# A change to a kernel

A Trainium2 kernel in Tile. Each change is traced through the code before it is run; then its result is given, and at the end why.

## The inputs

From the reference program:

~~~python
D_MODEL = 1024
BATCH = 1
SEQ = 256
DEPTH = 1
N_MEM = 256
NORM_EPS = 1e-6
NEG_INF = -1e30
MIX_WIDTH = D_MODEL
MOBA_WIDTH = MIX_WIDTH // 2
RET_WIDTH = MIX_WIDTH - MOBA_WIDTH
MOBA_HEAD_DIM = 64
MOBA_HEADS = MOBA_WIDTH // MOBA_HEAD_DIM
MOBA_BLOCK = 256
MOBA_TOPK = 3
MOBA_Q_BLOCK = 32
ROPE_THETA = 500000.0
ROPE_DIM = MOBA_HEAD_DIM // 4
RET_HEADS = 4
RET_V_DIM = RET_WIDTH // RET_HEADS
RET_QK_DIM = RET_V_DIM // 2
RET_CHUNK = 128
RET_THETA = 10000.0
CROSS_HEADS = 4
CROSS_HEAD_DIM = D_MODEL // CROSS_HEADS
D_FF = -(-8 * D_MODEL // (3 * 256)) * 256
W_MQ = MOBA_WIDTH
W_MK = MOBA_WIDTH
W_MV = MOBA_WIDTH
W_RQ = RET_HEADS * RET_QK_DIM
W_RK = RET_HEADS * RET_QK_DIM
W_RV = RET_WIDTH
W_RG = RET_WIDTH
IN_PROJ_WIDTH = W_MQ + W_MK + W_MV + W_RQ + W_RK + W_RV + W_RG
kernel_name = "hymba_moba_retnet_sandwich_layer"
_drawn_inputs = setup_inputs
def setup_inputs(seed: int = 0) -> dict:
    key = jax.random.key(seed)
    ks = jax.random.split(key, 16)
    def w(k, shape, fan_in):
        return jax.random.normal(k, shape, jnp.float32) * (fan_in ** -0.5)
    def gain(k):
        return 1.0 + 0.05 * jax.random.normal(k, (DEPTH, D_MODEL), jnp.float32)
    return {
        "x": jax.random.normal(ks[0], (BATCH, SEQ, D_MODEL), jnp.float32),
        "mem": jax.random.normal(ks[1], (BATCH, N_MEM, D_MODEL), jnp.float32),
        "g_pre_mix": gain(ks[2]),
        "w_in": w(ks[3], (DEPTH, D_MODEL, IN_PROJ_WIDTH), D_MODEL),
        "w_out": w(ks[4], (DEPTH, MIX_WIDTH, D_MODEL), MIX_WIDTH),
        "g_post_mix": gain(ks[5]),
        "g_pre_cross": gain(ks[6]),
        "g_mem": gain(ks[7]),
        "w_cq": w(ks[8], (DEPTH, D_MODEL, D_MODEL), D_MODEL),
        "w_ckv": w(ks[9], (DEPTH, D_MODEL, 2 * D_MODEL), D_MODEL),
        "w_co": w(ks[10], (DEPTH, D_MODEL, D_MODEL), D_MODEL),
        "g_post_cross": gain(ks[11]),
        "g_pre_ffn": gain(ks[12]),
        "w_gate_up": w(ks[13], (DEPTH, D_MODEL, 2 * D_FF), D_MODEL),
        "w_down": w(ks[14], (DEPTH, D_FF, D_MODEL), D_FF),
        "g_post_ffn": gain(ks[15]),
    }
def setup_inputs(seed=0):
    import zlib
    import numpy as np
    out = dict(_drawn_inputs(seed))
    spreads = {}
    factors = {}
    for name, (base, spread) in spreads.items():
        noise = np.random.default_rng([zlib.crc32(name.encode()), seed]).standard_normal(out[name].shape)
        drawn = base * np.exp(spread * noise) if base else spread * noise
        out[name] = __import__('jax').numpy.asarray(drawn.astype(out[name].dtype))
    for name, factor in factors.items():
        out[name] = (out[name] * factor).astype(out[name].dtype)
    return out
~~~

## The kernel

This version passes the check below. Parts that the changes do not touch are left out, as marked.

~~~python
from contextlib import ExitStack
import concourse.bass as bass
import concourse.tile as tile
from concourse import mybir
from concourse._compat import with_exitstack
F32 = mybir.dt.float32
F32R = mybir.dt.float32r
BF16 = mybir.dt.bfloat16
AF = mybir.ActivationFunctionType
ALU = mybir.AluOpType
AX = mybir.AxisListType
P = 128
D = 1024
EPS = 1e-6
# ... lines 15 to 22 stand in the diff
ON_CHIP = (3, 4, 2, 1)
# ... lines 24 to 30 stand in the diff
ROW_TILES = tuple(int(what[1:]) for what in USE if what[0] == "r")
ROWS_AT = FFN_Q
SEVEN_AT = ROWS_AT + 2 * len(ROW_TILES)
DOWN_AT = SEVEN_AT + 8 * len(SEVEN)
WAIT = {
    "cpb0": 2, "cpb1": 1, "cpv0": 7, "cpv1": 1, "cu0": 3, "cu1": 4, "ex_c0": 2, "ex_c1": 1, "ex_m00": 0,
    "ex_m10": 0, "ex_m11": 5, "f0_0": 8, "f0_1": 5, "g_add": 1, "g_silu": 5, "gate0": 3, "gate1": 6,
    "gp1": 5, "gp2": 0, "k_add": 0, "k_hl": 3, "lag": 2, "ret": 9, "low": 6, "mq": 0, "mb": 0, "mrow": 4, "ms": 21, "mst": 5,
# ... lines 39 to 42 left out
    "xs": 11, "fg0": 4, "fg1": 0, "xw_cross0": 4, "xw_cross1": 3, "xw_mix0": 4, "xw_mix1": 0,
# ... lines 44 to 48 left out
def tile_hybrid_layer(
    ctx: ExitStack,
# ... lines 51 to 55 left out
    gpost: bass.AP,
    consts: bass.AP,
    weights: bass.AP,
    out: bass.AP,
):
# ... lines 61 to 68 stand in the diff
    pt4 = ctx.enter_context(tc.tile_pool(name="pt4", bufs=3))
    actp = ctx.enter_context(tc.tile_pool(name="actp", bufs=1))
    sm = ctx.enter_context(tc.tile_pool(name="sm", bufs=12))
    psS = ctx.enter_context(tc.tile_pool(name="psS", bufs=1, space=bass.MemoryType.PSUM))
    psB = ctx.enter_context(tc.tile_pool(name="psB", bufs=1, space=bass.MemoryType.PSUM))
    psC = ctx.enter_context(tc.tile_pool(name="psC", bufs=1, space=bass.MemoryType.PSUM))
    def tok(t):
        return slice(t * P, (t + 1) * P)
    def tmp2k(name):
        return t2k.tile([P, 512], F32, tag="t2k", name=name)
# ... lines 79 to 81 left out
    def accS(name, slot=None):
# ... lines 83 to 86 left out
    def accB(name, slot=None):
# ... lines 88 to 100 left out
    x_sb = cpool.tile([P, 2, D], F32, tag="x", name="x_sb")
    junk = cpool.tile([P, D], BF16, tag="junk", name="junk")
# ... lines 103 to 108 left out
    T = {}
    rstd = {}
    emitted = set()
    def need(*keys):
        missing = [k for k in keys if k not in emitted]
        assert not missing, missing
# ... lines 115 to 175 stand in the diff
            if plus is not None:
                nc.vector.tensor_tensor(out=raw, in0=raw, in1=sums[(g, plus)][:, part, :], op=ALU.add)
            if more is not None:
# ... lines 179 to 186 stand in the diff
            nc.vector.tensor_scalar(v[:, :n], ss0, EPS, None, op0=ALU.add)
        else:
            nc.vector.tensor_scalar(v[:, :n], ss0, ss1, EPS, op0=ALU.add, op1=ALU.add)
        r = cpool.tile([P, 8], F32, tag=f"r_{key}", name=f"r_{key}")
        nc.gpsimd.tensor_tensor(out=r[:, :n], in0=v[:, :n], in1=mhalf[:, :n], op=ALU.pow)
        rstd[key] = r
        return r
    def mean_square(dst, src, n):
        nc.scalar.activation(junk[:, :n], src, AF.Square, scale=1.0 / 32.0, accum_out=dst)
    def gain_split(name, g, src, k):
        dst, cols = T[name], slice(0, 256)
        emitted.update(((name, k, 0), (name, k, 1)))
        nc.scalar.activation(dst[:, 0, k, cols], src, AF.Copy, scale=gp[:, g, k:k + 1])
        nc.vector.scalar_tensor_tensor(dst[:, 1, k, cols], src, gp[:, g, k:k + 1], dst[:, 0, k, cols].bitcast(F32),
                                       op0=ALU.mult, op1=ALU.subtract)
    def split4(name, k0, t, c, n=4):
        dst = T[name][:, 0] if name == "fT" else T[name]
        nc.scalar.activation(dst[:, 0, k0:k0 + n, tok(t)], c[:, :n, :], AF.Copy)
        nc.vector.tensor_tensor(out=dst[:, 1, k0:k0 + n, tok(t)], in0=c[:, :n, :],
                                in1=dst[:, 0, k0:k0 + n, tok(t)].bitcast(F32), op=ALU.subtract)
        emitted.update((name, k, t) for k in range(k0, k0 + n))
    def evac(dst, acc, r):
        nc.scalar.activation(dst, acc, AF.Copy, scale=r)
    def row_rms(key):
# ... lines 211 to 214 left out
        nc.scalar.activation(T[f"R_{key}"], c[:, 0:2, :].rearrange("p t k -> p (t k)"), AF.Copy)
    active = []
    step_no = [0]
    resumed = [0]
    def spawn(gen, wait=0):
        active.append([step_no[0] + wait, gen])
    def run_side():
        for item in list(active):
            while item[0] <= step_no[0]:
                resumed[0] += 1
                try:
                    item[0] = step_no[0] + next(item[1])
                except StopIteration:
                    active.remove(item)
                    break
    def moba_qk(kind, t, acc):
        nat = tmp2k(f"nat_{kind}{t}")
        evac(nat, acc, rstd[f"x{t}"][:, 0:1])
        v = nat.rearrange("p (h d) -> p h d", h=8)
        tmp = tmp2k(f"rt_{kind}{t}")
# ... lines 235 to 242 left out
        nc.vector.tensor_tensor(out=v[:, :, 0:16], in0=rc, in1=rt, op=ALU.add)
        yield WAIT[f"rope_{kind}{t}"]
        c = accC(f"c_{kind}{t}")
        for j in range(4):
            nc.tensor.transpose(c[:, j, :], nat[:, j * P:(j + 1) * P], ident)
        nc.scalar.activation(T[f"{kind}T"][:, :, tok(t)], c, AF.Copy)
        emitted.add(f"{kind}{t}")
    def softmax_unit(key, n, keys, scale, fill, row=None, finish=None, after=None):
        hn = n // 2
        s = T.get(f"s_{key}") or [accS(f"s_{key}{b}") for b in range(2)]
# ... lines 253 to 255 left out
        sums = small(f"sum_{key}")
        rs = small(f"rs_{key}")
        p = p4.tile([P, D], F32, tag="p4", name=f"p_{key}")
# ... lines 259 to 292 left out
    def masked_banks(t, g):
# ... lines 294 to 297 left out
        one, two = [s.rearrange("p (h k) -> p h k", k=keys) for s in T[f"s_m{t}{g}"]]
# ... lines 299 to 301 left out
    def moba_unit(t, g, after=None):
# ... lines 303 to 343 left out
    def ret_qk(t, acc):
# ... lines 345 to 360 left out
        nc.scalar.activation(T["rkT"][:, :, tok(t)], c[:, 2:4, :], AF.Copy)
        emitted.add(f"rqk{t}")
    def ret_scores():
        need("rqk0", "rqk1")
        for kb in range(2):
# ... lines 366 to 368 left out
            for j in range(2):
                for e in range(2):
                    rows = slice(64 * e, 64 * e + 64)
                    nc.tensor.matmul(s[e][:, j * n:(j + 1) * n], T["rkT"][rows, j, tok(kb)],
                                     T["rqT"][rows, j, kb * P:256], start=True, stop=True)
            for e in range(2):
                if kb == 0 or e == 0:
                    buf = tmp2k(f"ra{kb}{e}")
# ... lines 377 to 382 left out
    def ret_out(t):
        need("rv0", f"rv{t}")
        o = accS(f"ro{t}")
        v = T["rv"]
        for h in range(4):
            dst = o[:, h * P:(h + 1) * P]
            nc.tensor.matmul(dst, T[f"ra0{h % 2}"][:, h // 2, tok(t)], v[:, 0, h * P:(h + 1) * P], start=True, stop=(t == 0),
                             skip_group_check=True)
            if t == 1:
                nc.tensor.matmul(dst, T[f"ra1{h % 2}"][:, h // 2, :], v[:, 1, h * P:(h + 1) * P], start=False, stop=True,
# ... lines 393 to 398 left out
        on = tmp2k(f"on{t}")
# ... lines 400 to 404 left out
    def ret_gate(t, acc):
        sg = tmp2k(f"rsg{t}")
        nc.scalar.activation(sg, acc, AF.Silu, scale=rstd[f"x{t}"][:, 0:1])
        on = T[f"ron{t}"]
# ... lines 409 to 415 left out
    sums_x = {}
    def load_gpost(i, wait=0):
        if wait:
            yield wait
        g = cpool.tile([P, D], F32, tag="gpost", name=f"gpost{i}")
        nc.sync.dma_start(g, gpost[i:i + 1, :].to_broadcast([P, D]))
        T["gpost"] = g
        yield 0
    def post_half(stage, t, half, acc):
        key = f"{stage}{t}"
        if key not in posts:
# ... lines 427 to 429 left out
        cg[half] = tmp2k(f"cg_{key}{half}")
        nc.vector.tensor_tensor(out=cg[half], in0=acc, in1=T["gpost"][:, half * 512:(half + 1) * 512], op=ALU.mult)
    def post_add(stage, t):
        ss, cg = posts.pop(f"{stage}{t}")
        r = inv_rms(f"p_{stage}{t}", ss[:, 0:1], ss[:, 1:2])
        for half in range(2):
            xs = x_sb[:, t, half * 512:(half + 1) * 512]
            nc.vector.scalar_tensor_tensor(xs, cg[half], r[:, 0:1], xs, op0=ALU.mult, op1=ALU.add)
    def post_and_pre(stage, t, g, dst_name, key):
        post_add(stage, t)
        yield WAIT[f"xa_{stage}{t}"]
        ss = small(f"ssx_{stage}{t}")
# ... lines 442 to 453 stand in the diff
                k = half * 4 + j
                nc.tensor.transpose(a[:, j * P:(j + 1) * P], src[:, k * P:(k + 1) * P], ident)
            for j in range(4):
                k = half * 4 + j
                nc.scalar.activation(dst[:, 0, k, tok(t)], a[:, j * P:(j + 1) * P], AF.Copy, scale=gp[:, g, k:k + 1])
            for j in range(4):
                k = half * 4 + j
# ... lines 461 to 467 stand in the diff
        if stage == "cross" and t == 1 and SEVEN:
            spawn(token_sums(), WAIT["ts"])
    def keep_tokens(t, half, g, a):
        for j in range(4):
            k = half * 4 + j
            if k % 2 == 0 and t == 0:
                sums_x[k // 2] = tmp2k(f"xs{k // 2}")
            nc.scalar.activation(sums_x[k // 2][:, (k % 2) * 256 + t * P:(k % 2) * 256 + t * P + P],
                                 a[:, j * P:(j + 1) * P], AF.Copy, scale=gp[:, g, k:k + 1])
        emitted.add(("xs", half, t))
        yield 0
    def tri(dst, a, b, start, stop):
        nc.tensor.matmul(dst, a[0], b[0], start=start, stop=False, skip_group_check=True)
        nc.tensor.matmul(dst, a[0], b[1], start=False, stop=False, skip_group_check=True)
        nc.tensor.matmul(dst, a[1], b[0], start=False, stop=stop, skip_group_check=True)
    def hi_lo(hi, lo, src):
        nc.scalar.activation(hi, src, AF.Copy)
        nc.vector.tensor_tensor(out=lo, in0=src, in1=hi.bitcast(F32), op=ALU.subtract)
    def half_tiles(name):
        return [pt4.tile([P, 4, 256], F32R, tag="pt4", name=f"{name}{i}") for i in range(2)]
    def cross_unit(t):
        def fill(s):
            qh, ql, kh, kl = T["cqh"], T["cql"], T["ckh"], T["ckl"]
            for h in range(4):
                for kk in range(2):
                    k = 2 * h + kk
                    tri(s[h // 2][:, (h % 2) * 256:(h % 2 + 1) * 256],
                        (qh[:, k, tok(t)], ql[k // 4][:, k % 4, tok(t)]), (kh[:, k, :], kl[:, k, :]), kk == 0, kk == 1)
                if h == 1:
                    yield WAIT[f"sc_c{t}"]
            emitted.add(f"cs{t}")
        def finish(b, src):
            if "pth" not in T:
                need("cs0", "cs1")
                T["pth"] = actp.tile([P, 8, 256], F32R, tag="ret", name="pth")
                T["ptl"] = half_tiles("ptl")
            hi_lo(T["pth"][:, 4 * b:4 * b + 4, tok(t)], T["ptl"][b][:, :, tok(t)], src)
            emitted.add(f"pc{t}{b}")
        return softmax_unit(f"c{t}", 4, 256, 0.0625, fill, rstd[f"x1{t}"], finish)
    def cross_pv(hp):
        need(f"pc0{hp}", f"pc1{hp}")
        for pair in range(2):
            a = accS(f"co{hp}{pair}").rearrange("p (j q) -> p j q", j=2)
            k0 = 4 * hp + 2 * pair
            h = k0 // 2
            for i in range(2):
                n = slice((k0 + i) * P, (k0 + i + 1) * P)
                for mb in range(2):
                    tri(a[:, i, :], (T["cvh"][:, mb, n], T["cvl"][:, mb, n]),
                        (T["pth"][:, 2 * h + mb, :], T["ptl"][hp][:, 2 * pair + mb, :]), mb == 0, mb == 1)
            hi_lo(T["oT"][:, 0, k0:k0 + 2, :], T["oT"][:, 1, k0:k0 + 2, :], a)
            emitted.update(("oT", k0 + i, t) for i in range(2) for t in range(2))
            if pair == 0:
                yield WAIT[f"cpb{hp}"]
    def ffn_gate_T(i, acc):
        buf = tmp2k(f"sg{i}")
        T[f"sg{i}"] = buf
        sg = buf[:, 0:256]
        nc.scalar.activation(sg, acc[:, 256:512], AF.Copy)
        yield WAIT["g_add"]
        nc.vector.tensor_tensor(out=sg, in0=acc[:, 0:256], in1=sg, op=ALU.add)
        yield WAIT["g_silu"]
        nc.scalar.activation(sg, sg, AF.Silu)
        emitted.add(f"sg{i}")
    def ffn_up_T(i, acc):
        buf = T.pop(f"sg{i}")
        f = buf[:, 256:512]
        nc.scalar.activation(f, acc[:, 256:512], AF.Copy)
        yield WAIT["u_add"]
        nc.vector.tensor_tensor(out=f, in0=acc[:, 0:256], in1=f, op=ALU.add)
        yield WAIT["u_mul"]
        need(f"sg{i}")
# ... lines 540 to 543 left out
        dst = T["f5"] if i >= 20 else T["fT"][:, (i // 4) % 2]
        hi_lo(dst[:, 0, i % 4, :], dst[:, 1, i % 4, :], f)
        emitted.update(("fT", i, t) for t in range(2))
        if i < 20:
            emitted.difference_update(("fT", i - 8, t) for t in range(2))
    def token_sums():
# ... lines 550 to 558 stand in the diff
                                    op=ALU.subtract)
            nc.vector.tensor_tensor(out=c[:, 256:384], in0=c[:, 128:256], in1=x[:, 0:P], op=ALU.subtract)
            nc.vector.tensor_tensor(out=c[:, 384:512], in0=c[:, 256:384], in1=x[:, 256:384], op=ALU.add)
            yield WAIT["ts0"]
            hi_lo(T["comb"][i][:, 0].rearrange("p c m -> p (c m)"), T["comb"][i][:, 1].rearrange("p c m -> p (c m)"), c)
            emitted.add(f"comb{i}")
            yield WAIT["ts1"]
    def token_operand(m, i):
        plain_k = {1: (2 * i, 0), 2: (2 * i + 1, 0), 4: (2 * i + 1, 1)}
        if m in plain_k:
            k, t = plain_k[m]
            return T["x2T"][:, 0, k, tok(t)], T["x2T"][:, 1, k, tok(t)]
        need(f"comb{i}")
        c = {7: 0, 5: 1, 6: 2, 3: 3}[m]
        return T["comb"][i][:, 0, c, :], T["comb"][i][:, 1, c, :]
    def f_store(g, t, f):
# ... lines 575 to 577 left out
        dst = T["fT"][:, g % 2]
        nc.scalar.activation(dst[:, 0, :, tok(t)], c, AF.Copy)
        nc.vector.tensor_tensor(out=dst[:, 1, :, tok(t)], in0=c, in1=dst[:, 0, :, tok(t)].bitcast(F32), op=ALU.subtract)
        emitted.update(("fT", 4 * g + i, t) for i in range(4))
        emitted.difference_update(("fT", 4 * g - 8 + i, t) for i in range(4))
    parts = {}
    def seven_done(g, m, acc):
        if m == 1:
            accs[(g, "Z")] = home_bank(g, "Z")
            nc.scalar.activation(accs[(g, "Z")], acc, AF.Copy)
        elif m in (5, 6):
            parts[(g, m)] = tmp2k(f"s{m}_{g}")
            nc.scalar.activation(parts[(g, m)], acc, AF.Copy)
        elif m == 2:
            parts[(g, 1)] = tmp2k(f"s1_{g}")
            nc.scalar.activation(parts[(g, 1)], acc, AF.Silu)
            emitted.add(("silu", g))
        elif m == 3:
            need(("silu", g))
            f = parts[(g, 6)]
            nc.vector.tensor_tensor(out=f, in0=acc, in1=f, op=ALU.subtract)
            nc.vector.tensor_tensor(out=f, in0=f, in1=parts[(g, 1)], op=ALU.mult)
            yield WAIT["s_t0"]
            f_store(g, 0, f)
        elif m == 7:
            nc.vector.tensor_tensor(out=parts[(g, 5)], in0=parts[(g, 5)], in1=acc, op=ALU.subtract)
        else:
            sg = tmp2k(f"sg1_{g}")
            nc.scalar.activation(sg, acc, AF.Silu)
            yield WAIT["s_mul"]
            nc.vector.tensor_tensor(out=sg, in0=parts[(g, 5)], in1=sg, op=ALU.mult)
# ... lines 609 to 611 left out
    def final(t, n):
        nc.sync.dma_start(out[tok(t), n], x_sb[:, t, n])
    def in_done(chunk, t, acc):
# ... lines 615 to 623 left out
        elif chunk == 3:
            evac(T["rv"][:, t, :], acc, rstd[f"x{t}"][:, 0:1])
            emitted.add(f"rv{t}")
# ... lines 627 to 631 left out
        else:
            evac(T["mv"][:, t, :], acc, rstd[f"x{t}"][:, 0:1])
            emitted.add(f"mv{t}")
# ... lines 635 to 674 left out
    def co_done(c, t, acc):
        post_half("cross", t, c, acc)
        if c == 1:
            spawn(post_and_pre("cross", t, 3, "x2T", "x2"))
            if t == 1:
                spawn(load_gpost(2, WAIT["gp2"]))
    def down_done(half, acc):
# ... lines 682 to 684 left out
        ss, cg = posts.pop("ffn0")
        mean_square(ss[:, 1:2], acc, 512)
        r = inv_rms("p_ffn0", ss[:, 0:1], ss[:, 1:2])
        cg[1] = tmp2k("cg_ffn01")
        nc.vector.tensor_tensor(out=cg[1], in0=acc, in1=T["gpost"][:, 512:1024], op=ALU.mult)
        for h in range(2):
            xs = x_sb[:, 0, h * 512:(h + 1) * 512]
            nc.vector.scalar_tensor_tensor(xs, cg[h], r[:, 0:1], xs, op0=ALU.mult, op1=ALU.add)
        for a, b in zip(FIRST_OUT, FIRST_OUT[1:]):
            final(0, slice(a, b))
    ends = []
    def last_done(a, b, src):
        if not ends:
            T["cg"] = p4.tile([P, D], F32, tag="p4", name="cg_ffn1")
            T["ss"] = small("ss_ffn1")
        ends.append(a)
# ... lines 701 to 705 left out
        if n == 2:
            T["ss_sum"] = small("ss_sum")
            nc.vector.tensor_tensor(out=T["ss_sum"][:, 0:1], in0=ss[:, 0:1], in1=ss[:, 1:2], op=ALU.add)
        if n == 3:
            for a, b in zip(LAST_OUT, LAST_OUT[1:]):
                xs = x_sb[:, 1, a:b]
                nc.vector.scalar_tensor_tensor(xs, cg[:, a:b], r[:, 0:1], xs, op0=ALU.mult, op1=ALU.add)
                final(1, slice(a, b))
    steps = []
    nq = [0]
    def col_steps(order, tiles, done, st, skip=0):
        count, seen = {}, {}
        for c, _ in order:
            count[c] = count.get(c, 0) + 1
        base = nq[0]
        nq[0] += len(order)
        seqs = [(i, t) for ts in tiles for i in range(len(order)) for t in ts]
        for i, t in seqs:
            c, kp = order[i]
            s = seen.get((c, t), 0)
# ... lines 726 to 728 left out
            steps.append(("col", base + i, t, st, kp, (c, t), s == 0, s + 1 == count[c], done))
    def row_steps(tiles, done, st):
        for i in tiles:
            for half in range(2):
                steps.append(("row", nq[0], half, st, i, done))
            nq[0] += 1
# ... lines 735 to 742 left out
    early = [(c, kp) for kp in range(4) for c in (0, 1)]
    for q in range(EARLY):
        for c in range(2):
            steps.append(("first", q, c))
            if q == 0 and c == 0:
                steps.append(("none", 0))
    col_steps(early, both, in_done, "xT", EARLY)
    for c in range(2, 6):
        col_steps(plain([c]), both, in_done, "xT")
    mark("out")
    for c in range(2):
        col_steps([(c, kp) for kp in (2, 3, 0, 1)], both, out_done, "mixT")
    mark("k")
    row_steps(range(8), k_done, "memT")
    mark("cq")
    row_steps(range(8), cq_done, "x1T")
# ... lines 759 to 764 stand in the diff
        return ffn_up_T(i - 100, acc) if i >= 100 else ffn_gate_T(i, acc)
    def add(q_item):
        items.append(q_item)
        return len(items) - 1
    def seven_items(g, w0):
        b = {"11": w0, "12": w0 + 2, "21": w0 + 4, "22": w0 + 6}
        one, two, three = HOMES[g][:3]
        held = HOMES[g][3] if three else None
        here = g in ON_CHIP
        plus = {1: three if held == "12" else None, 5: two if here else None, 6: three if held == "21" else None,
                3: three if held == "12" else None}
        more = {1: "12", 5: "22", 6: "21", 3: "12"}
        chain = {m: (kind, w, home, plus.get(m), None if plus.get(m) else more.get(m))
                 for m, kind, w, home in ((1, "first", "11", one), (3, "first", "22", two), (5, "sum", None, one),
                                          (6, "sum", None, one), (7, "sum", None, two), (4, "sum", None, one))}
        if held == "21":
            chain[2] = ("first", "21", three, None, None)
        if held == "12":
            for part in range(2):
                beside[(g, one, part)] = (three, b["12"] + part)
        made = {(2, part): ("w", b["21"] + part) for part in range(2)}
        for m, (kind, source, home, plus, more) in chain.items():
            for part in range(2):
                made[(m, part)] = (kind, b[source] + part if source else None, g, home, part, plus,
                                   None if more is None else b[more] + part, m)
        return made
    def seven_step(g, m, part, q):
        acc = {1: "X", 6: "X", 7: "X", 4: "X", 2: "Z", 5: "Y", 3: "Y"}[m]
        begin = part == 0 and m in (1, 5)
        steps.append(("seven", q, g, m, part, acc, begin))
    place = {}
    made = {g: seven_items(g, SEVEN_AT + 8 * n) for n, g in enumerate(SEVEN)}
    for what in SPLIT + [f"d{k}" for k in DOWN_END]:
        if what[0] == "r":
            w = ROWS_AT + 2 * ROW_TILES.index(int(what[1:]))
            place[what] = [add(("w", w + up)) for up in range(2)]
        elif what[0] == "d":
            place[what] = add(("w", DOWN_AT + int(what[1:])))
        else:
            place[what] = [add(made[int(what[0])][(int(what[2]), part)]) for part in range(2)]
    for what in USE:
        if what[0] == "r":
            for up in range(2):
                for half in range(2):
                    steps.append(("row", place[what][up], half, "x2T", int(what[1:]) + 100 * up, gu_done))
        elif what[0] == "d":
            k = int(what[1:])
            for t in range(2):
                steps.append(("down", place[what], t, k // 4, k % 4, (0, 1)))
        else:
            for part in range(2):
                seven_step(int(what[0]), int(what[2]), part, place[what][part])
    blocks = [(place[f"d{k}"], k) for k in DOWN_END]
    for q, k in blocks:
        steps.append(("down", q, 0, k // 4, k % 4, (0, 1)))
    for half, piece in ((1, (0, 256)), (0, (0, 512)), (1, (256, 512))):
        for q, k in blocks:
            steps.append(("down", q, 1, k // 4, k % 4, (half,), piece))
    NQ = len(items)
    for tag in ("qv", "kT", "ret"):
        used = [q for q, item in enumerate(items) if item[0] != "w" and tag in (item[3], item[5])]
        kept[tag] = used[0], used[-1]
    loads, last_read = {}, {}
    for q, item in enumerate(items):
        if item[0] == "w":
            continue
        kind, w, g, home, part, plus = item[:6]
        if kind == "first":
            firsts[q] = [(g, home, part, w)]
            if (g, home, part) in beside:
                firsts[q].append((g, beside[(g, home, part)][0], part, beside[(g, home, part)][1]))
            for key in firsts[q]:
                loads.setdefault(key[:2], []).append(key)
        for h in (home, plus):
            if h:
                last_read[(g, h)] = q
    if HOME_LOADS != "early":
        for home in ("kT", "qv", "ret"):
            users = [key for key in loads if key[1] == home]
            for a, b in zip(users, users[1:]):
                follows[b] = a
                released.setdefault(last_read[a], []).extend(sorted(loads[b], key=lambda k: k[2]))
    last_use, first_use = {}, {}
    for i, s in enumerate(steps):
        last_use[s[1]] = i
        first_use.setdefault(s[1], i)
    due = {NQ: len(steps)}
    for q in reversed(range(NQ)):
        due[q] = min(first_use[q], due[q + 1] - 1)
    after = {}
    for q, item in enumerate(items):
# ... lines 856 to 863 stand in the diff
    warm = accC("warm").rearrange("p j k -> p (j k)")
    def one(n):
        return nc.const_aps.tensor(1.0, [P, n], BF16)
    for _ in range(WARM):
        nc.tensor.matmul(warm, one(P), one(512), start=True, stop=True)
    qv = actp.tile([P, 2048], F32, tag="qv", name="qv")
    T["qT"] = qv[:, 0:1024].rearrange("p (j m) -> p j m", j=4)
    T["mv"] = qv[:, 1024:2048].rearrange("p (t d) -> p t d", t=2)
    kr = actp.tile([P, 2048], F32, tag="kT", name="kr")
    T["kT"] = kr[:, 0:1024].rearrange("p (j m) -> p j m", j=4)
    T["rqT"] = kr[:, 1024:1536].rearrange("p (j m) -> p j m", j=2)
    T["rkT"] = kr[:, 1536:2048].rearrange("p (j m) -> p j m", j=2)
    rvd = actp.tile([P, 2048], F32, tag="ret", name="rvd")
    T["rv"] = rvd[:, 0:1024].rearrange("p (t d) -> p t d", t=2)
# ... lines 878 to 895 stand in the diff
    def mem_stats():
        mn = []
        for t in range(2):
            m = pt4.tile([P, D], F32, tag="pt4", name=f"memn{t}")
            nc.sync.dma_start(m, mem[tok(t), :])
            mn.append(m)
# ... lines 902 to 904 left out
        for t in range(2):
            ss = small(f"ss_mem{t}")
            mean_square(ss[:, 0:1], mn[t], D)
# ... lines 908 to 910 left out
    def x_load():
        for t in range(2):
            nc.sync.dma_start(x_sb[:, t, :], x[tok(t), :])
        nc.sync.dma_start(cst[:, :C_DEC], consts[:, :C_DEC])
        yield 0
    def x_stats():
        for t in range(2):
            ss = small(f"ss_x{t}")
            mean_square(ss[:, 0:1], x_sb[:, t, :], D)
            inv_rms(f"x{t}", ss[:, 0:1])
        yield 0
    def mem_split():
        mr = [p4.tile([P, 4, 256], F32, tag="p4", name=f"mr{i}") for i in range(2)]
        for i in range(2):
            nc.sync.dma_start(mr[i], memT[:, 4 * i:4 * i + 4, :])
        yield 4
        st_tile("memT", "stA")
# ... lines 928 to 951 stand in the diff
        if i == starts["out"] - 2:
            spawn(mem_split(), 0)
        if i == starts["k"]:
            st_tile("x1T", "stB")
            T["ckh"] = actp.tile([P, 8, 256], F32R, tag="kT", name="ckh")
            T["ckl"] = actp.tile([P, 8, 256], F32R, tag="qv", name="ckl")
        if i == starts["cq"]:
            T["cqh"] = actp.tile([P, 8, 256], F32R, tag="ret", name="cqh")
# ... lines 960 to 966 stand in the diff
            T["fT"] = f
# ... lines 968 to 994 stand in the diff
        elif s[0] == "row":
            _, q, half, st, nt, done = s
            if half == 0:
                accs["row"] = accB(f"acc{i}", 1 + q % 2 if q >= FFN_Q else None)
            acc = accs["row"]
            if half == 0:
                need(*[(st, k, t) for k in range(8) for t in range(2)])
# ... lines 1002 to 1004 left out
            ops = [(k, 1) for k in wide] + [(k, 0) for k in narrow]
            if q % 2 and half == 0:
                ops = ops[2:] + ops[:2]
            for k, w in ops:
# ... lines 1009 to 1018 stand in the diff
        elif s[0] == "down":
            _, q, t, j, kk, halves = s[:6]
            c0, c1 = s[6] if len(s) > 6 else (0, 512)
            for half in halves:
                dk = (t, half)
                first = dk not in downs
                if first:
                    downs[dk] = accS(f"down{t}{half}")
                acc = downs[dk]
                last = 4 * j + kk == DOWN_END[-1]
# ... lines 1029 to 1036 stand in the diff
                nc.tensor.matmul(bank, fl, wh, start=False, stop=last, skip_group_check=True)
                if last and t:
                    last_done(half * 512 + c0, half * 512 + c1, bank)
                elif last:
                    down_done(half, acc)
        elif s[0] == "seven":
            _, q, g, m, part, name, begin = s
# ... lines 1044 to 1055 stand in the diff
        if i in opening:
            opening[i]()
        if i in late:
            spawn(late[i]())
        run_side()
        quiet = resumed[0] == 0
        resumed[0] = 0
# ... lines 1063 to 1069 stand in the diff
                near = due[q] - i <= (WAIT["near"] if i - split_at[q - 1] >= 2 else WAIT["now"])
            else:
# ... lines 1072 to 1077 stand in the diff
def _layout(inputs):
    import numpy as np
    a = {k: np.asarray(v) for k, v in inputs.items()}
    def cols(w, c0, order, n=512):
        return [w[kp * 256:(kp + 1) * 256, c0:c0 + n].reshape(2, P, n).transpose(1, 0, 2).reshape(P, 2 * n)
# ... lines 1083 to 1086 left out
    blocks += [w_in[k * P:(k + 1) * P, 0:D] for k in k4]
# ... lines 1088 to 1094 left out
    def rows(w, i):
        return [w[:, i * P:(i + 1) * P].reshape(8, P, P).transpose(1, 0, 2).reshape(P, D)]
# ... lines 1097 to 1102 left out
    for half in range(2):
# ... lines 1104 to 1109 left out
    def quarter(k_half, c0):
        ks = [2 * i + k_half for i in range(4)]
        return [np.concatenate([gu[k * P:(k + 1) * P, c0:c0 + 512] for k in ks[2 * b:2 * b + 2]], axis=1) for b in range(2)]
    def seven(j):
        return [b for k_half in range(2) for c0 in (512 * j, ff + 512 * j) for b in quarter(k_half, c0)]
# ... lines 1115 to 1118 left out
    weights = np.stack(blocks)
# ... lines 1120 to 1126 left out
    c[:, C_ID:C_ID + P] = np.eye(P, dtype=f4)
    i = np.arange(P)
    c[:, C_MASK + P:C_MASK + 2 * P] = np.where(i[None, :] <= i[:, None], 0.0, -1e30)
    pos = np.arange(256, dtype=f4)
    m_inv = np.power(f4(500000.0), -np.arange(8, dtype=f4) * f4(2.0) / f4(16)).astype(f4)
    r_inv = (f4(1.0) / np.power(f4(10000.0), np.linspace(0.0, 1.0, 32, dtype=f4))).astype(f4)
    for inv, oc, os_ in ((m_inv, C_MCOS, C_MSIN), (r_inv, C_RCOS, C_RSIN)):
        ang = pos[:, None] * inv[None, :]
        co, si = np.cos(ang), np.sin(ang)
        d = 2 * inv.shape[0]
        for t in range(2):
            rows = slice(t * P, (t + 1) * P)
            c[:, oc + t * d:oc + (t + 1) * d] = np.concatenate([co[rows], co[rows]], axis=1)
            c[:, os_ + t * d:os_ + (t + 1) * d] = np.concatenate([-si[rows], si[rows]], axis=1)
    diff = np.arange(256, dtype=np.float64)[None, :] - i[:, None]
# ... lines 1142 to 1145 left out
    return {
# ... lines 1147 to 1152 left out
        "weights": weights,
    }
def kernel(**inputs):
# ... lines 1156 to 1161 left out
    for name, v in _layout(inputs).items():
        arrays[f"in_{name}_dram"] = v
        args.append(nc.dram_tensor(f"in_{name}_dram", v.shape, _mybir.dt.from_np(v.dtype), kind="ExternalInput").ap())
    args.append(nc.dram_tensor("out_0_dram", (256, D), _mybir.dt.float32, kind="ExternalOutput").ap())
# ... lines 1166 to 1169 left out
~~~

## The check

Each version is built for the chip and then run in the instruction-level simulator with its race detector on. The run must end, and the outputs must be finite and agree with the reference within bounds. A version can fail by a data race, a semaphore race, a deadlock, NaN or inf, wrong values, a read of memory that it has not written, or a refusal by the build. The simulator fills memory that was never written with NaN and refuses most reads of bytes that still belong to an earlier tile. Tile gives a tile its slot at its first write; tiles of one tag take their slots in the order in which the code first writes them, while other ready work may be reordered; a deadlock over slots is found when the kernel is built. The race detector takes semaphore waits and drains, with what follows from them, as order. Queue order serves between TensorE's matmuls and transposes, except in the row-tile case below; on another engine it does not order a compute instruction's write after an earlier compute instruction's read, whatever the distance. It also counts as data races, when nothing orders them, two engines on one PSUM bank and 32-partition quadrant, reads included; two matmuls from different row tiles of one tiling mode into one bank and quadrant; and two Pool instructions in which different Q7 cores both read or both write the same 16 partitions, the cores being counted from each operand's start partition. A wait on an engine's compute instruction covers its earlier compute instructions. Most reads of SBUF or PSUM bytes last written under another tensor's name are refused, padding included.

## Change 1, to the kernel above

~~~diff
--- before.py
+++ after.py
@@ -15,8 +15,11 @@
 MOBA_HEADS = 8
 RET_HEADS = 4
 CROSS_HEADS = 4
-RING = 9
+PAGES = 24
 RAW = 6
+CO_HELD = (2, 3)
+PT_HELD = 1
+KEEP_X = 1
 FFN_Q = 64
 HOMES = {0: ('kT', 'qv', None, ''), 1: ('ret', 'qv', None, ''), 2: ('qv', 'kT', 'ret', '21'), 3: ('qv', 'kT', 'ret', '21'), 4: ('kT', 'qv', 'ret', '12')}
 SEVEN = tuple(HOMES)
@@ -24,7 +27,7 @@
 HOME_LOADS = "late-pool"
 USE = '0:1 1:1 0:2 1:2 r20 r21 0:5 0:6 0:3 0:7 0:4 d20 1:5 d0 1:6 d1 1:3 d2 d3 1:7 d21 1:4 2:1 d4 2:2 2:5 2:6 2:3 2:7 d5 2:4 3:1 d7 3:2 d9 d6 d8 3:5 3:6 3:3 3:7 d10 3:4 d11 d12 d13 d14 4:1 4:5 4:2 4:6 4:3 4:7 d15 4:4'.split()
 SPLIT = '0:1 1:1 0:2 1:2 r20 0:5 r21 0:6 0:3 0:7 0:4 d20 1:5 d0 1:6 d1 1:3 d2 d3 1:7 d21 1:4 2:1 2:2 d4 2:5 2:6 2:3 2:7 d5 2:4 3:2 3:1 d7 d6 d9 d8 3:5 3:3 3:6 3:7 3:4 d10 d12 d11 d14 d13 4:1 4:2 4:5 4:6 4:3 d15 4:7 4:4'.split()
-LEAD = 4
+LEAD = 12
 DOWN_END = (16, 17, 18, 19)
 FIRST_OUT = (0, 512, 768, 1024)
 LAST_OUT = (0, 768, 1024)
@@ -61,8 +64,7 @@
     nc = tc.nc
     ctx.enter_context(tc.manual_schedule())
     cpool = ctx.enter_context(tc.tile_pool(name="cpool", bufs=1))
-    hlp = ctx.enter_context(tc.tile_pool(name="hlp", bufs=RING))
-    rawp = ctx.enter_context(tc.tile_pool(name="rawp", bufs=RAW))
+    pagep = ctx.enter_context(tc.tile_pool(name="pagep", bufs=1))
     stp = ctx.enter_context(tc.tile_pool(name="stp", bufs=1))
     t2k = ctx.enter_context(tc.tile_pool(name="t2k", bufs=7))
     p4 = ctx.enter_context(tc.tile_pool(name="p4", bufs=2))
@@ -115,61 +117,84 @@
     def st_tile(name, tag):
         T[f"{name}_k"] = stp.tile([P, 8, 512], F32R, tag=tag, name=name)
         T[name] = T[f"{name}_k"].rearrange("p k (s m) -> p s k m", s=2)
-    raws, hls = {}, {}
+    hls, raws = {}, {}
     items = [("w", q) for q in range(FFN_Q)]
-    queue = []
+    queue, early, loaded = [], [], set()
     sums = {}
     def load_home(engine, g, home, part, w):
         if part == 0:
             sums[(g, home)] = actp.tile([P, 2, D], F32, tag=home, name=f"sum_{home}{g}")
         engine.dma_start(sums[(g, home)][:, part, :], weights[w])
-    def load_weight():
-        if not queue:
-            return
-        free = ("oT", 7, 1) in emitted
-        q = queue.pop(next(n for n, q in enumerate(queue) if free or items[q][0] == "w"))
-        kind, w = items[q][:2]
-        if kind == "w":
-            raws[q] = rawp.tile([P, D], F32, tag="raw", name=f"raw{q}")
-            nc.sync.dma_start(raws[q], weights[w])
-        else:
-            for key in firsts[q]:
-                if key[:2] not in follows:
-                    load_home(nc.sync, *key)
-            load_weight()
-    homes = {}
-    ringed = []
+        loaded.add((g, home, part))
+    slots, kept, loans, page_free = {}, {}, {}, {}
     split_at = {}
-    kept = {}
     beside = {}
     firsts, follows, released = {}, {}, {}
-    def free_home(q, i):
-        if len(ringed) < RING or last_use[ringed[-RING]] + WAIT["lag"] <= i:
-            return "hl"
+    def pages(i):
+        tags = [f"g{n}" for n in range(PAGES)]
+        tags = [tag for tag in tags if page_free.get(tag, -1) <= i]
+        return sorted(tags, key=lambda tag: page_free.get(tag, -1))
+    def take_page(name, dtype, tag, until):
+        page_free[tag] = until
+        return pagep.tile([P, D], dtype, tag=tag, name=name)
+    def free_slots(q, i):
+        tags = []
+        if CO_AT <= q < CO_AT + 8 and i >= starts["co"] - 1:
+            tags += [f"st{n}" for n, k in enumerate(CO_HELD) if q == CO_AT + k]
         if q >= FFN_Q and ("oT", 7, 1) in emitted:
-            for tag, (a, b) in kept.items():
-                if not a - WAIT["ret"] < q <= b and (tag not in homes or last_use[homes[tag]] + WAIT["lag"] <= i):
-                    return tag
-        return None
-    def split_weight(q, parts=1, home="hl"):
+            tags += [tag for tag, (a, b) in kept.items() if not a - WAIT["ret"] < q <= b]
+        tags = [tag for tag in tags if tag not in slots or last_use[slots[tag]] + WAIT["lag"] <= i]
+        if tags:
+            return tags[:1]
+        two = pages(i - WAIT["lag"])[:2]
+        return two if len(two) == 2 else []
+    def take_slot(q, tags):
+        if len(tags) == 2:
+            hls[q] = [take_page(f"hl{q}{e}", F32R, tag, last_use[q]) for e, tag in enumerate(tags)]
+            return
+        tag = tags[0]
+        slots[tag] = q
+        if tag[:2] == "st":
+            if not loans:
+                loans["st"] = stp.tile([P, 2, 2, D], F32R, tag="stA", name="co_hl")
+            hls[q] = [loans["st"][:, int(tag[2]), e, :] for e in range(2)]
+        else:
+            h = actp.tile([P, 2, D], F32R, tag=tag, name=f"hl{q}")
+            hls[q] = [h[:, e, :] for e in range(2)]
+    def take_raw(q, i):
+        tag = pages(i)[0]
+        raws[q] = (take_page(f"raw{q}", F32, tag, 10 ** 6), tag)
+        return raws[q][0]
+    def load_weight(i=-1, most=99):
+        if ("oT", 7, 1) in emitted:
+            for q in [q for q in early if pending_split and q <= pending_split[0] + LEAD
+                      and all(key[:2] in follows or key[1] not in slots or last_use[slots[key[1]]] <= i for key in firsts[q])]:
+                early.remove(q)
+                for key in firsts[q]:
+                    if key[:2] not in follows:
+                        load_home(nc.sync, *key)
+        while queue and most:
+            if len(raws) >= RAW or not pages(i):
+                return
+            q = queue.pop(0)
+            most -= 1
+            nc.sync.dma_start(take_raw(q, i), weights[items[q][1]])
+    def split_weight(q, parts=1, tags=None):
         kind = items[q][0]
         if kind == "w":
-            raw = raws.pop(q)
+            raw, page = raws.pop(q)
         else:
-            g, tag, part = items[q][2:5]
-            raw = sums[(g, tag)][:, part, :]
-        if home == "hl":
-            ringed.append(q)
-            h = hlp.tile([P, 2, D], F32R, tag="hl", name=f"hl{q}")
-        else:
-            homes[home] = q
-            h = actp.tile([P, 2, D], F32R, tag=home, name=f"hl{q}")
+            g, home, part = items[q][2:5]
+            raw = sums[(g, home)][:, part, :]
+        take_slot(q, tags)
+        if kind == "w":
+            page_free[page] = step_no[0]
+        hi, lo = hls[q]
         w = D // parts
         for i in range(parts):
             n = slice(i * w, (i + 1) * w)
-            nc.scalar.activation(h[:, 0, n], raw[:, n], AF.Copy)
-            nc.vector.tensor_tensor(out=h[:, 1, n], in0=raw[:, n], in1=h[:, 0, n].bitcast(F32), op=ALU.subtract)
-        hls[q] = h
+            nc.scalar.activation(hi[:, n], raw[:, n], AF.Copy)
+            nc.vector.tensor_tensor(out=lo[:, n], in0=raw[:, n], in1=hi[:, n].bitcast(F32), op=ALU.subtract)
         split_at[q] = step_no[0]
         if kind != "w":
             plus, more = items[q][5:7]
@@ -179,8 +204,6 @@
                 nc.gpsimd.dma_start(raw, weights[more], accum_op=ALU.add)
             for key in released.get(q, ()):
                 load_home(nc.gpsimd if HOME_LOADS == "late-pool" else nc.sync, *key)
-        if kind == "w":
-            load_weight()
     def inv_rms(key, ss0, ss1=None, n=1):
         v = small(f"v_{key}")
         if ss1 is None:
@@ -442,12 +465,12 @@
         mean_square(ss[:, 0:1], x_sb[:, t, :], D)
         inv_rms(f"{key}{t}", ss[:, 0:1])
         yield WAIT[f"xw_{stage}{t}"]
-        dst = T[dst_name]
         src = x_sb[:, t, :]
         if stage == "cross":
             src = p4.tile([P, D], F32, tag="p4", name=f"xn{t}")
             nc.scalar.activation(src, x_sb[:, t, :], AF.Copy, scale=rstd[f"{key}{t}"][:, 0:1])
             yield WAIT[f"xn{t}"]
+        dst = T[dst_name]
         for half in range(2):
             a = accS(f"xt_{stage}{t}{half}")
             for j in range(4):
@@ -461,7 +484,7 @@
                 nc.vector.scalar_tensor_tensor(dst[:, 1, k, tok(t)], a[:, j * P:(j + 1) * P], gp[:, g, k:k + 1],
                                                dst[:, 0, k, tok(t)].bitcast(F32), op0=ALU.mult, op1=ALU.subtract)
                 emitted.add((dst_name, k, t))
-            if stage == "cross":
+            if stage == "cross" and KEEP_X:
                 spawn(keep_tokens(t, half, g, a), WAIT[f"xk{t}"])
             if half == 0:
                 yield WAIT[f"xh_{stage}{t}"]
@@ -550,9 +573,17 @@
         T["comb"] = [(pt4 if i < 3 else p4).tile([P, 2, 4, P], F32R, tag="pt4" if i < 3 else "p4", name=f"comb{i}")
                      for i in range(4)]
         for i in range(4):
-            need(("xs", i // 2, 0), ("xs", i // 2, 1))
-            x = sums_x[i]
-            pair = x.rearrange("p (e m) -> p e m", e=2)
+            if KEEP_X:
+                need(("xs", i // 2, 0), ("xs", i // 2, 1))
+                x = sums_x[i]
+                pair = x.rearrange("p (e m) -> p e m", e=2)
+            else:
+                need(*[("x2T", 2 * i + e, t) for e in range(2) for t in range(2)])
+                x = tmp2k(f"xs{i}")
+                pair = x.rearrange("p (e m) -> p e m", e=2)
+                ks = slice(2 * i, 2 * i + 2)
+                nc.vector.tensor_tensor(out=pair, in0=T["x2T"][:, 0, ks, :].bitcast(F32),
+                                        in1=T["x2T"][:, 1, ks, :].bitcast(F32), op=ALU.add)
             c = tmp2k(f"cs{i}")
             nc.vector.tensor_tensor(out=c[:, 0:256].rearrange("p (e m) -> p e m", e=2),
                                     in0=x[:, 0:256].rearrange("p (e m) -> p e m", e=2), in1=pair[:, :, P:256],
@@ -759,6 +790,7 @@
     mark("v")
     col_steps(plain([0, 1]), both, v_done, "memT")
     mark("co")
+    CO_AT = nq[0]
     col_steps([(0, 0), (0, 1), (1, 0), (1, 1), (0, 2), (0, 3), (1, 2), (1, 3)], first_then, co_done, "oT")
     mark("ffn")
     def gu_done(i, acc):
@@ -856,8 +888,10 @@
         if item[0] == "sum":
             after[q] = max(p for p in range(q) if items[p][0] != "w" and items[p][2:5] == item[2:5])
     nc.gpsimd.memset(mhalf, -0.5)
-    raws[0] = rawp.tile([P, D], F32, tag="raw", name="raw0")
-    nc.scalar.dma_start(raws[0][:, 0:512], weights[0, :, 0:512])
+    pending_split = list(range(2, NQ))
+    for q in range(2):
+        take_raw(q, -1)
+    nc.scalar.dma_start(raws[0][0][:, 0:512], weights[0, :, 0:512])
     xr = [p4.tile([P, 4, 256], F32, tag="p4", name=f"xr{i}") for i in range(2)]
     nc.scalar.dma_start(xr[0][:, 1, :], gx[:, 288:544])
     nc.scalar.preload_act_table(AF.Exp)
@@ -878,18 +912,16 @@
     T["decay"] = rvd[:, 1024:2048].rearrange("p (h i) -> p h i", h=RET_HEADS)
     st_tile("xT", "stA")
     st_tile("mixT", "stB")
-    raws[1] = rawp.tile([P, D], F32, tag="raw", name="raw1")
     nc.sync.dma_start(xg, gx[:, 0:288])
-    nc.sync.dma_start(raws[0][:, 512:1024], weights[0, :, 512:1024])
-    nc.sync.dma_start(raws[1][:, 0:512], weights[1, :, 0:512])
-    nc.sync.dma_start(raws[1][:, 512:1024], weights[1, :, 512:1024])
+    nc.sync.dma_start(raws[0][0][:, 512:1024], weights[0, :, 512:1024])
+    nc.sync.dma_start(raws[1][0][:, 0:512], weights[1, :, 0:512])
+    nc.sync.dma_start(raws[1][0][:, 512:1024], weights[1, :, 512:1024])
     nc.sync.dma_start(xr[0][:, 2:4, :], gx[:, 544:1056].rearrange("p (k m) -> p k m", k=2))
-    queue[:] = sorted((q for q in range(2, len(items)) if items[q][0] in ("w", "first")),
-                      key=lambda q: q if items[q][0] == "w" else q - LEAD + 0.5)
-    load_weight()
-    load_weight()
+    queue[:] = [q for q in range(2, NQ) if items[q][0] == "w"]
+    early[:] = [q for q in range(NQ) if items[q][0] == "first"]
+    load_weight(-1, 2)
     nc.sync.dma_start(xr[1], gx[:, 1056:2080].rearrange("p (k m) -> p k m", k=4))
-    load_weight()
+    load_weight(-1, 1)
     def x_split(*ks):
         for k in ks:
             gain_split("xT", 0, xr[k // 4][:, k % 4, :], k)
@@ -928,24 +960,24 @@
         for k in range(8):
             gain_split("memT", 2, mr[k // 4][:, k % 4, :], k)
             yield 1
-    raw = raws.pop(0)
-    hls[0] = hlp.tile([P, 2, D], F32R, tag="hl", name="hl0")
-    ringed.append(0)
+    raw, page = raws.pop(0)
+    take_slot(0, free_slots(0, 99))
+    page_free[page] = -1
+    hi, lo = hls[0]
     for c in range(2):
         n = slice(c * 512, (c + 1) * 512)
         if c == 0:
-            nc.vector.tensor_copy(hls[0][:, 0, n], raw[:, n])
+            nc.vector.tensor_copy(hi[:, n], raw[:, n])
             gain_split("xT", 0, xg[:, 32:288], 0)
         else:
-            nc.scalar.activation(hls[0][:, 0, n], raw[:, n], AF.Copy)
-        nc.vector.tensor_tensor(out=hls[0][:, 1, n], in0=raw[:, n], in1=hls[0][:, 0, n].bitcast(F32), op=ALU.subtract)
-    load_weight()
+            nc.scalar.activation(hi[:, n], raw[:, n], AF.Copy)
+        nc.vector.tensor_tensor(out=lo[:, n], in0=raw[:, n], in1=hi[:, n].bitcast(F32), op=ALU.subtract)
+    load_weight(-1, 1)
     x_split(1)
-    split_weight(1, 2)
+    split_weight(1, 2, free_slots(1, 99))
     x_split(2, 3)
     opening = {4: lambda: x_split(4, 5), 7: lambda: x_split(6, 7)}
     late = {WAIT["xd"]: x_load, WAIT["xs"]: x_stats, WAIT["ms"]: mem_stats}
-    pending_split = list(range(2, NQ))
     accs, downs = {}, {}
     for i, s in enumerate(steps):
         step_no[0] = i
@@ -960,7 +992,7 @@
             T["cql"] = half_tiles("cql")
         if i == starts["v"]:
             st_tile("oT", "stB")
-        if i == starts["co"]:
+        if i == starts["co"] + CO_HELD[-1] + 9:
             st_tile("x2T", "stA")
         if i == starts["ffn"]:
             f = stp.tile([P, 2, 2, 4, 256], F32R, tag="stB", name="fT")
@@ -968,27 +1000,27 @@
         if s[0] == "first":
             _, q, c = s
             need(("xT", q, 0))
-            h = hls[q][:, :, c * 512:(c + 1) * 512]
+            h = [w[:, c * 512:(c + 1) * 512] for w in hls[q]]
             for a, (hx, hw) in enumerate(((0, 0), (1, 0), (0, 1))):
                 for t in range(2):
                     begin = q == 0 and a == 0
                     if begin:
                         accs[(c, t)] = accS(f"acc{c}{t}")
-                    nc.tensor.matmul(accs[(c, t)], T["xT"][:, hx, q, tok(t)], h[:, hw, :], start=begin, stop=False)
+                    nc.tensor.matmul(accs[(c, t)], T["xT"][:, hx, q, tok(t)], h[hw], start=begin, stop=False)
         elif s[0] == "col":
             _, q, t, st, kp, key, first, last, done = s
             if first:
                 accs[key] = accC(f"acc{i}").rearrange("p j k -> p (j k)") if st == "memT" and key == (1, 0) else accB(f"acc{i}")
             acc = accs[key]
-            h = hls[q].rearrange("p s (k n) -> p s k n", k=2)
+            h = [w.rearrange("p (k n) -> p k n", k=2) for w in hls[q]]
             for kk in range(2):
                 k = 2 * kp + kk
                 need((st, k, t))
                 xh = T[st][:, 0, k, tok(t)]
                 xl = T[st][:, 1, k, tok(t)]
-                nc.tensor.matmul(acc, xh, h[:, 0, kk, :], start=(first and kk == 0), stop=False)
-                nc.tensor.matmul(acc, xh, h[:, 1, kk, :], start=False, stop=False)
-                nc.tensor.matmul(acc, xl, h[:, 0, kk, :], start=False, stop=(last and kk == 1))
+                nc.tensor.matmul(acc, xh, h[0][:, kk, :], start=(first and kk == 0), stop=False)
+                nc.tensor.matmul(acc, xh, h[1][:, kk, :], start=False, stop=False)
+                nc.tensor.matmul(acc, xl, h[0][:, kk, :], start=False, stop=(last and kk == 1))
             if last:
                 del accs[key]
                 done(key[0], t, acc)
@@ -1009,10 +1041,10 @@
                 begin = half == 0 and (k, w) == ops[0]
                 end = half == 1 and (k, w) == ops[-1]
                 if w:
-                    nc.tensor.matmul(acc, hls[q][:, 0, k * P:(k + 1) * P], T[f"{st}_k"][:, k, :], start=begin, stop=end,
+                    nc.tensor.matmul(acc, hls[q][0][:, k * P:(k + 1) * P], T[f"{st}_k"][:, k, :], start=begin, stop=end,
                                      skip_group_check=True)
                 else:
-                    nc.tensor.matmul(acc[:, 0:256], hls[q][:, 1, k * P:(k + 1) * P], T[st][:, 0, k, :], start=begin,
+                    nc.tensor.matmul(acc[:, 0:256], hls[q][1][:, k * P:(k + 1) * P], T[st][:, 0, k, :], start=begin,
                                      stop=end, skip_group_check=True)
             if half == 1:
                 spawn(done(nt, acc))
@@ -1029,8 +1061,8 @@
                 need(("fT", 4 * j + kk, t))
                 f = T["f5"] if j == 5 else T["fT"][:, j % 2]
                 fh, fl = f[:, 0, kk, tok(t)], f[:, 1, kk, tok(t)]
-                wh = hls[q][:, 0, half * 512 + c0:half * 512 + c1]
-                wl = hls[q][:, 1, half * 512 + c0:half * 512 + c1]
+                wh = hls[q][0][:, half * 512 + c0:half * 512 + c1]
+                wl = hls[q][1][:, half * 512 + c0:half * 512 + c1]
                 bank = acc[:, c0:c1]
                 nc.tensor.matmul(bank, fh, wh, start=first, stop=False, skip_group_check=True)
                 nc.tensor.matmul(bank, fh, wl, start=False, stop=False, skip_group_check=True)
@@ -1044,12 +1076,12 @@
             if begin:
                 accs[(g, name)] = home_bank(g, name)
             acc = accs[(g, name)]
-            h = hls[q].rearrange("p s (k n) -> p s k n", k=2)
+            h = [w.rearrange("p (k n) -> p k n", k=2) for w in hls[q]]
             for kk in range(2):
                 xh, xl = token_operand(m, 2 * part + kk)
                 end = part == 1 and kk == 1
                 for n, (a, w) in enumerate(((xh, 0), (xh, 1), (xl, 0))):
-                    nc.tensor.matmul(acc, a, h[:, w, kk, :], start=begin and kk == 0 and n == 0, stop=end and n == 2,
+                    nc.tensor.matmul(acc, a, h[w][:, kk, :], start=begin and kk == 0 and n == 0, stop=end and n == 2,
                                      skip_group_check=True)
             if part == 1:
                 spawn(seven_done(g, m, accs[(g, name)]))
@@ -1063,7 +1095,7 @@
         if pending_split:
             q = pending_split[0]
             paced = q <= 2 + WAIT["pace"] * 0.01 * i
-            home = free_home(q, i)
+            home = (q in raws if items[q][0] == "w" else items[q][2:5] in loaded) and free_slots(q, i)
             hold = 0 <= i - starts["ffn"] + WAIT["hold0"] < WAIT["hold"] and q - s[1] > WAIT["hold_low"]
             if q >= FFN_Q:
                 paced = q not in after or split_at[after[q]] + WAIT["sum"] <= i
@@ -1072,6 +1104,7 @@
                 near = q - s[1] <= WAIT["low"]
             if paced and home and not hold and (quiet or near):
                 split_weight(pending_split.pop(0), 2 if q < 4 else 1, home)
+        load_weight(i)
     step_no[0] += 1000
     run_side()
     assert not active and not pending_split
~~~

### Trace

1. Hunks in order.
   - Constants: `RING` goes; `PAGES = 24`, `CO_HELD = (2, 3)`, `KEEP_X = 1` come in; `LEAD` goes from 4 to 12.
   - Pools `hlp` (9) and `rawp` (6) become `pagep`, `bufs=1`, tags g0 to g23.
   - The weight loader is rewritten: `load_home` records `loaded`; `pages`, `take_page`, `free_slots`, `take_slot` and `take_raw` are new; `load_weight(i, most)` and `split_weight` are rewritten; the load at the end of `split_weight` goes.
   - `dst = T[dst_name]` moves below the yields.
   - `keep_tokens` and `token_sums` get a `KEEP_X` branch.
   - `CO_AT` is recorded.
   - The prologue fills pages for raw 0 and 1, then `queue` and `early`.
   - The `x2T` tile moves to `starts["co"] + 12`.
   - Operands change from `hls[q][:, e, ...]` to `hls[q][e]`.
   - The split gate tests for loaded data, and `load_weight(i)` ends each step.

2. Space. Old: 9 × 8 KiB + 6 × 4 KiB = 96 KiB. New: 24 × 4 KiB = 96 KiB. `co_hl` is [P,2,2,1024] at 4 bytes = 16 KiB, equal to a [P,8,512] `stA` tile. No growth.

3. Page bookkeeping, first trips. `take_raw(q, -1)` for q = 0, 1 gives g0, g1 at 10**6. `load_weight(-1, 2)` gives raw2, raw3 pages g2, g3; the next call gives raw4 g4. `take_slot(0, free_slots(0, 99))` sees unused pages and gives g5, g6. `page_free[g0] = -1`, and after the last read of raw0 is emitted, `load_weight(-1, 1)` puts raw5 in g0. Does that DMA overtake the reads? Both are Tile tiles of one tag, so the new tile waits for the old one's readers. `split_weight(1)` takes g7, g8. Both halves of raw0 and raw1 are written by DMA under those names before the reads.

4. Middle trip. A hi/lo page is marked `last_use[q]`. `load_weight(i)` takes pages with `page_free <= i`, and it runs after the step's matmuls are emitted, so every old reader precedes the new write in the code. Splits use `pages(i - WAIT["lag"])`, still later. A raw page is released inside `split_weight` only after `take_slot`, so hi and lo never land on their own source. No release depends on an instruction emitted later, which excludes a slot cycle on the pages.

5. Can raws starve the splits? `len(raws) >= RAW` stops at 6, leaving 18 pages, nine pairs, the old ring's number. `queue` keeps ascending order of "w" items and `pending_split` is ascending, so the head item's raw is among the loaded ones. A late split would be a KeyError in the build; the pacing values for it are partly left out.

6. Name `early`. It is set to [] and later rebound by `early = [(c, kp) ...]`. Does `early[:] = ...` corrupt the steps? `col_steps(early, ...)` has already appended its tuples, and the closure reads the newest binding. No harm.

7. The `stA` loan. Items `CO_AT + 2` and `+ 3` take `st0`, `st1` only from `i >= starts["co"] - 1`. At that step the last "v" matmul reading `memT` is emitted before the split, so `co_hl` follows all `memT` readers. The steps of "co" with `first_then` (its line is left out; the name and the constant 9 fit t=0 over eight items, then t=1) put the last use of item +3 at co + 8 + 3 = co + 11. `x2T` is made at co + 12. Order memT, co_hl, x2T holds, and each quarter of `co_hl` is written by its own split before its reads.

8. Is `T["x2T"]` there when asked for? For t=0 c=1 ends at co + 7 and spawns `post_and_pre`; it yields `xa_cross0`, then 4, then `xn0`, giving co + 11 plus two left-out waits. Their sum must be at least 1. The moved `dst` line reads late, at that point. The printed lines do not contradict it. For t=1 it is eight steps later.

9. Home tags. `kept` starts at 64 (kT), 80 (qv: `0:3` after 0:1, 1:1, 0:2, 1:2, r20, 0:5, r21, 0:6) and 66 (ret). With `WAIT["ret"]` = 9 only qv admits hi/lo, for q ≤ 71. Item 64 takes it, used at ffn + 0. `early` may load `sum_qv0` when the head is ≥ 68 and `last_use[64] <= i`, so from ffn + 0. Could an item up to 71 then still take qv at ffn + 2, over a live sum tile? `free_slots` does not look at the sum tile. It would need the head to be 68 to 71 at ffn + 2. Pages at ffn − 1: items 62 and 63 hold four and raws at most six, leaving 14, seven pairs for 65 to 71. So the splits can be past 71 by then; `hold` and `near` values are left out. This stays possible, not shown.

10. Later homes. `follows` keys are loaded at the split of `last_read`, and the gate `items[q][2:5] in loaded` keeps "first" from reading early; "sum" items have the same key. Part 0 precedes part 1 in `early`, so the tile exists before part 1's DMA. The accumulate DMA into `raw` is unchanged, and Tile orders it.

11. Operands. `hls[q][e]` is [P, D] F32R; `rearrange("p (k n) -> p k n", k=2)` gives 512 columns, and rows use k·128 to k·128 + 128. These are the same data as the old second index. SBUF base partition 0 throughout, so row tiles do not change. PSUM banks and start flags are untouched; the Trainium skill's PSUM page ties accumulation to the first matmul's flag in the bank, and that stays put.

12. `KEEP_X = 1` keeps the old `sums_x` path; the other branch is never run.

13. Weighing. No certain fault appears. The riskiest new access is the qv tag between ffn + 0 and ffn + 2, followed by `x2T` at co + 12. For the loan, `if i == starts["co"] + CO_HELD[-1] + 9` closes the order; for qv, the gate on `last_use[slots[key[1]]] <= i` protects the hi/lo side, and enough free pages exist for the rest. A pass is the likelier forecast, with a slot deadlock as the main alternative.

Verdict before the run: it passes the check (chance of passing: 69 in 100).

### Result

The version deadlocked.

~~~text
DeadlockException: Deadlock detected!
Tile hl70_2288 (needed by I-2289, InstActivation from kernel.py::196) is waiting for a slot of tag 'qv' of pool 'actp' (bufs=1); all of that tag's slots are held by sum_qv0_2264.
Tile raw96_2414 (needed by I-2415, InstDMACopy from kernel.py::181) is waiting for a slot of tag 'g5' of pool 'pagep' (bufs=1); all of that tag's slots are held by raw72_1991.
If the tiles on a line above must be live at the same time, raise bufs= for their tag or give some of them another tag.
  line 1199, in kernel: with _tile.TileContext(nc) as tc:
~~~

## Trying a fix

Step 9 left this open: `hl70` is an item up to 71, granted `qv` after `sum_qv0` was loaded there. Raw 96's wait on `g5`, held by raw 72, likely follows, split 72 being emitted after split 70. `free_slots` must refuse loaded home tags before their range.

~~~diff
--- before.py
+++ after.py
@@ -143,5 +143,6 @@
             tags += [f"st{n}" for n, k in enumerate(CO_HELD) if q == CO_AT + k]
         if q >= FFN_Q and ("oT", 7, 1) in emitted:
-            tags += [tag for tag, (a, b) in kept.items() if not a - WAIT["ret"] < q <= b]
+            tags += [tag for tag, (a, b) in kept.items()
+                     if q > b or q <= a - WAIT["ret"] and not any(key[1] == tag for key in loaded)]
         tags = [tag for tag in tags if tag not in slots or last_use[slots[tag]] + WAIT["lag"] <= i]
         if tags:
~~~

Once `sum_qv0` is in `loaded`, items 70 and 71 must take two pages or wait; after item `b` the tag is open as before. Six raws leave 18 pages, nine pairs, so splits can go on and raw 72 frees `g5`. Space is unchanged. The risk is a split that now comes after its first use, a KeyError, or another slot cycle behind this one; neither is visible in the printed lines, so a pass is likely. Chance of passing: 82 in 100.

The patched version passed the check.

The run confirms that closing a loaded home tag to items before its range cures the deadlock; raw 96's wait on `g5` went with it. That wait was not tested apart, and the patched version was not run on a chip. The patch gives up only `qv` as a spare slot for items up to 71 after the load, and those items take pages once two are free. The pages and the early load stay.

## Why change 1 failed

The pool `actp` has `bufs=1`, so each of its tags has one slot, and by the check's text tiles of one tag are first written, and so given the slot, in the order of the code. Under `tc.manual_schedule()`, which makes each engine issue its instructions in the order written, a tenant whose reader is written after the next tenant's first write on the same engine can therefore not be followed by that tenant. Here that tenant is `sum_qv0`: the splits of items 80 and 81 read it with `nc.scalar.activation`, and they are emitted after the split of item 70, whose `nc.scalar.activation` is the first write of `hl70`.

Before the change, `free_home` returned `"hl"` first when the ring had room, and `LEAD = 4` queued item 80's load behind raw 76.

On a chip. The build stops while the instructions are being ordered, so no program exists and nothing reaches a chip.

The trace in hindsight. Step 9 reached the place: "`free_slots` does not look at the sum tile." Its window arithmetic, 80 − 9 = 71 and head 68, was right. It then left the case as "possible, not shown", because free pages might carry items 65 to 71. But the code builds `tags` from the homes and returns `tags[:1]` before calling `pages(i - WAIT["lag"])`, so a spare page does not keep an item of 71 or below off `qv` once the older tenant's lag is over. The count also left out that at most one item is split in a step, whatever pages are free; `hl70` was granted `qv`, so its split came no earlier than ffn + 2.

The two gates also favour the fault: the load needs `last_use[slots[key[1]]] <= i`, while a split needs that plus `WAIT["lag"]`, which is 2. The sum can enter first and a split at 71 or below can follow.

Step 13 rests `qv` on "enough free pages exist for the rest". The passing run shows that pages were found for items 70 and 71, but in the failing run `free_slots` returned `qv` for item 70 without looking for a page. The load gate that step 13 cites does protect an older hi/lo tile from the sum; it does not keep a later hi/lo tile from queueing behind the sum.

To carry over. When two kinds of tile share a one-slot tag and a change moves a first write, check on each allocation path that the earlier tile's last reader does not have to wait behind the next tile's first write, and read the order in which the chooser tries its places before relying on a spare one.
